# A change to a kernel

A Trainium2 kernel in Tile for eight cores. Each change is traced through the code before it is run; then its result is given, and at the end why.

## The inputs

From the reference program:

~~~python
D_MODEL = 1024
BATCH = 1
SEQ = 256
DEPTH = 1
N_GROUPS = 4
GROUP_WIDTH = D_MODEL // N_GROUPS
HEADS = 4
HEAD_DIM = GROUP_WIDTH // HEADS
GDN_CONV = 4
GDN_CHUNK = 64
HGRN_CHUNK = 16
MOBA_BLOCK = 256
MOBA_TOPK = 3
MOBA_Q_CHUNK = 32
DIFF_DIM = HEAD_DIM // 2
ATTN_Q_BLOCK = 128
NORM_EPS = 1e-6
GDN_COLS = 4 * GROUP_WIDTH + 2 * HEADS
HGRN_COLS = 4 * GROUP_WIDTH
MOBA_COLS = 4 * GROUP_WIDTH
DIFF_COLS = 4 * GROUP_WIDTH
IN_COLS = GDN_COLS + HGRN_COLS + MOBA_COLS + DIFF_COLS
kernel_name = 'hybrid_parallel_heads_gdn_hgrn2_moba_diffattn'
_first_inputs = setup_float32
_narrow_inputs = setup_float32
~~~

The reference program's inputs, by name, type and shape, before any split over the cores:

~~~text
x: bfloat16 [1, 256, 1024]
pre_norm_g: bfloat16 [1, 1024]
post_norm_g: bfloat16 [1, 1024]
w_in: bfloat16 [1, 1024, 4104]
conv_w: bfloat16 [1, 4, 768]
gdn_a_log: bfloat16 [1, 4]
gdn_dt_bias: bfloat16 [1, 4]
gdn_norm_g: bfloat16 [1, 64]
hgrn_lb: bfloat16 [1, 256]
hgrn_norm_g: bfloat16 [1, 64]
diff_lq1: bfloat16 [1, 32]
diff_lk1: bfloat16 [1, 32]
diff_lq2: bfloat16 [1, 32]
diff_lk2: bfloat16 [1, 32]
diff_norm_g: bfloat16 [1, 64]
w_out: bfloat16 [1, 1024, 1024]
~~~

## The kernel

This version passes the check below. Parts that the changes do not touch are left out, as marked.

~~~python
import contextlib
import math
import numpy as np
import ml_dtypes
import concourse.bass as bass
from concourse import mybir
BF = mybir.dt.bfloat16
F16 = mybir.dt.float16
F32 = mybir.dt.float32
U8 = mybir.dt.uint8
ACT = mybir.ActivationFunctionType
ALU = mybir.AluOpType
AX = mybir.AxisListType
EPS = 1e-6
NEG = -30000.0
def input_shard_spec():
    return {}
def _tables():
    i = np.arange(128)
    r, c = i[:, None], i[None, :]
    tri = (r <= c).astype(np.float32)
    sl = (r > c).astype(np.float32)
    def blk(n):
        return (r // n) == (c // n)
    def lvl(n):
        return (blk(2 * n) & ((r // n) % 2 == 0) & ((c // n) % 2 == 1)).astype(np.float32)
    neg_incT = np.where(c >= r, 0.0, NEG)
# ... lines 28 to 43 left out
    core = np.zeros((8, 128, 384), np.float32)
# ... lines 45 to 53 left out
        core[p] = np.concatenate([b0, b1], axis=1)
        small[p, :, 0] = 0.125 if moba else 32 ** -0.5
        small[p, :, 1] = np.where(i < 64, 0.5, -0.5)
    core = np.concatenate([core.astype(ml_dtypes.bfloat16).view(np.uint16), small.view(np.uint16)], axis=2)
    return dict(ty=ty.view(ml_dtypes.bfloat16),
                core=core.view(ml_dtypes.bfloat16))
def kernel(tc, ins, outs):
    nc = tc.nc
    V, S, G, PE = nc.vector, nc.scalar, nc.gpsimd, nc.tensor
    out = outs[0]
    T = _tables()
    dr = {k: nc.inline_tensor(v, name="tab_" + k) for k, v in T.items()}
    pid = nc.partition_id()
    h = pid % 4
    ty = pid // 4
    E = mybir.EngineType
    order = {E.PE, E.Activation, E.DVE, E.SP, E.Pool}
    LNSET, TANHSET = "natural_log_exp_and_others", "exp_and_others"
    def mm(o, l, r, start=True, stop=True):
        return PE.matmul(o, l, r, start=start, stop=stop)
    def weave(main, fill, skip=0):
        for n, _ in enumerate(main):
            if n >= skip:
                next(fill, None)
        for _ in fill:
            pass
    with tc.sbuf_pool(name="sb", bufs=1) as sb:
        def st(shape, dt, name):
            return sb.tile(shape, dt, name=name)
        ident = st([128, 128], BF, "ident")
        xs = st([128, 2, 1024], BF, "xs")
        wa = st([128, 8, 128], BF, "wa")
        wb = st([128, 8, 64], BF, "wb")
        wc = st([128, 8, 192], BF, "wc")
        wd = st([128, 8, 128], BF, "wd")
        wab8 = st([128, 8, 8], BF, "wab8")
        pg8 = st([8, 128], BF, "pg8")
        tyt = st([128, 832], BF, "tyt")
        coret = st([128, 400], BF, "coret")
        cw = st([128, 4], BF, "cw")
        cwv = st([64, 4], BF, "cwv")
        al8 = st([128, 2, 4], BF, "al8")
# ... lines 96 to 106 left out
        gT = st([128, 8], F32, "gT")
        xT = st([128, 8, 256], BF, "xT")
        ss = st([128, 2], F32, "ss")
        rstd = st([128, 2], F32, "rstd")
        junk = st([128, 1024], BF, "junk")
        diag = st([128, 2, 128], F32, "diag")
        rstdB = st([128, 256], F32, "rstdB")
        y1T = [st([64, 128], BF, "y1T%d" % tt) for tt in range(2)]
        y2T = st([64, 256], BF, "y2T")
        bias, small = coret[:, 0:384], coret[:, 384:400].bitcast(F32)
        rstd_b = rstd[:].unsqueeze(2).to_broadcast([128, 2, 64])
        with tc.manual_schedule(engines=order):
# ... lines 119 to 121 left out
            def pt(shape, dt=F32):
                return pools["m"].tile(shape, dt, tag="ps", name="ps")
            def pf(shape, dt=F32):
                return pools["f"].tile(shape, dt, tag="pf", name="pf")
            @contextlib.contextmanager
            def arm_pools(nm):
                with (
                    tc.psum_pool(name="psw" + nm, bufs=5) as pools["m"],
                    tc.psum_pool(name="psf" + nm, bufs=3) as pools["f"],
                ):
                    yield
            xr = ins["x"][0].rearrange("(a p) d -> p a d", p=128)
            wr = ins["w_in"][0].rearrange("(k p) c -> p k c", p=128)
            base1 = 1032 - ty * 1032 + h * 64
            basez = 1800 - ty * 1024 + h * 64
            base2 = 3080 - ty * 1024 + h * 64
            def wload(dst, col):
                nc.sync.dma_start(out=dst, in_=wr[:, :, bass.ds(col, 64)])
            nc.sync.dma_start(out=xs[:, 0], in_=xr[:, 0])
            nc.scalar.dma_start(out=xs[:, 1], in_=xr[:, 1])
            S.preload_act_table_set(LNSET)
            nc.scalar.dma_start(out=pg8[:], in_=ins["pre_norm_g"][0].rearrange("(k p) -> k p", p=128))
            nc.scalar.dma_start(out=wab8[:], in_=wr[:, :, 768:776])
            wload(wa[:, :, 64:128], base1 + 256)
            wload(wa[:, :, 0:64], base1)
            cvr = ins["conv_w"][0].rearrange("j c -> c j")
            nc.sync.dma_start(out=cw[0:64, :], in_=cvr[bass.ds(h * 64, 64), :])
            nc.sync.dma_start(out=cw[64:128, :], in_=cvr[bass.ds(h * 64 + 256, 64), :])
            nc.sync.dma_start(out=tyt[:], in_=dr["ty"][bass.ds(ty, 1)].rearrange("o p c -> (o p) c"))
            nc.sync.dma_start(out=al8[:, 0], in_=ins["gdn_a_log"][0:1, :].to_broadcast([128, 4]))
            nc.sync.dma_start(out=al8[:, 1], in_=ins["gdn_dt_bias"][0:1, :].to_broadcast([128, 4]))
            wload(wb[:], base1 + 512)
            nc.sync.dma_start(out=cwv[:], in_=cvr[bass.ds(h * 64 + 512, 64), :])
            wload(wc[:, :, 64:128], base2 + 512)
            wload(wc[:, :, 0:64], basez)
            wload(wc[:, :, 128:192], base2 + 768)
            for j, n in enumerate(("gdn_norm_g", "hgrn_norm_g", "diff_norm_g")):
                nc.sync.dma_start(out=gains[:, j], in_=ins[n][0].unsqueeze(0).to_broadcast([128, 64]))
            nc.sync.dma_start(out=coret[:], in_=dr["core"][bass.ds(pid, 1)].rearrange("o p c -> (o p) c"))
            wload(wd[:, :, 0:64], base2)
            wload(wd[:, :, 64:128], base2 + 256)
            for j, n in enumerate(("diff_lq1", "diff_lk1", "diff_lq2", "diff_lk2")):
                nc.sync.dma_start(out=lq[:, j], in_=ins[n][0].unsqueeze(0).to_broadcast([128, 32]))
            wor = ins["w_out"][0]
            nc.sync.dma_start(out=wo[0:64, 0], in_=wor[768:1024].rearrange("(q g) n -> q g n", g=4))
            nc.sync.dma_start(out=wo[64:128, 0], in_=wor[512:768].rearrange("(q g) n -> q g n", g=4))
            nc.sync.dma_start(out=wo[0:64, 1], in_=wor[256:512].rearrange("(q g) n -> q g n", g=4))
            nc.sync.dma_start(out=wo[64:128, 1], in_=wor[0:256].rearrange("(q g) n -> q g n", g=4))
            nc.sync.dma_start(out=pg[:], in_=ins["post_norm_g"][0].unsqueeze(0).to_broadcast([128, 1024]))
            V.memset(zer[:], 0.0)
# ... lines 172 to 179 left out
            G.memset(nhalf[:], -0.5)
            def warm(n, ps):
                for _ in range(n):
                    mm(ps[:], zer[:, 0:128], zer[:])
            pw = psx_pool.tile([128, 512], F32, name="pw")
            warm(5, pw)
            psx = []
            for tt in range(2):
                psx.append(psx_pool.tile([128, 8, 128], BF, name="psx%d" % tt))
                for k in range(8):
                    PE.transpose(psx[tt][:, k], xs[:, tt, k * 128:(k + 1) * 128], ident[:])
                if tt == 0:
                    psg = psx_pool.tile([128, 8], BF, name="psg")
                    PE.transpose(psg[:], pg8[:], ident[0:8, 0:8])
                    V.tensor_copy(gT[:], psg[:])
                S.activation(junk[:], xs[:, tt], ACT.Square, accum_out=ss[:, tt:tt + 1])
            warm(4, pw)
            S.activation(rstd[:], ss[:], ACT.Ln, scale=1.0 / 1024, bias=epst[:])
            S.activation(rstd[:], rstd[:], ACT.Exp, scale=-0.5)
            for tt in range(2):
                V.tensor_tensor(
                    xT[:, :, tt * 128:(tt + 1) * 128], psx[tt][:],
                    gT[:].unsqueeze(2).to_broadcast([128, 8, 128]), ALU.mult)
                S.activation(diag[:, tt], ident32[:], ACT.Copy, scale=rstd[:, tt:tt + 1])
            def bcast_rstd():
                psr = pt([128, 256])
                for tt in range(2):
                    mm(psr[:, tt * 128:(tt + 1) * 128], ones32[:], diag[:, tt])
                S.copy(rstdB[:], psr[:])
            def proj_k(ps, w, ks):
                for k in ks:
                    mm(ps[:], w[:, k, :], xT[:, k, :], k == 0, k == 7)
            def gates(gz, gain, v2, nm):
                ps = pf([128, 2, 192])
                for tt in range(2):
                    for k in range(8):
                        mm(ps[:, tt], xT[:, k, tt * 128:(tt + 1) * 128], wc[:, k, :], k == 0, k == 7)
                        if k in (3, 7):
                            yield
                zc = st([128, 2, 2, 64], F32, "zc" + nm)
                for u in range(2):
                    V.tensor_tensor(zc[:, u], ps[:, :, u * 128:u * 128 + 64], rstd_b, ALU.mult)
                th = st([128, 2, 2, 64], F32, "th" + nm)
                S.activation(th[:], zc[:], ACT.Tanh, scale=0.5)
                V.tensor_tensor(v2[:], ps[:, :, 64:128], rstd_b, ALU.mult)
                yield
                for u in range(2):
                    if gain[u] is None:
                        V.scalar_tensor_tensor(gz[:, u], th[:, u], 1.0, zc[:, u], ALU.add, ALU.mult)
                    else:
                        V.scalar_tensor_tensor(zc[:, u], th[:, u], 1.0, zc[:, u], ALU.add, ALU.mult)
                        G.tensor_tensor(gz[:, u], zc[:, u], gain[u].unsqueeze(1).to_broadcast([128, 2, 64]), ALU.mult)
                yield
            def qk2(q, k):
                ps = pf([128, 256])
                for ks in (range(0, 3), range(3, 6), range(6, 8)):
                    proj_k(ps, wd, ks)
                    yield
                V.tensor_tensor(k[:], ps[64:128, :], rstdB[64:128, :], ALU.mult)
                V.scalar_tensor_tensor(q[:], ps[0:64, :], small[0:64, 0:1], rstdB[0:64, :], ALU.mult, ALU.mult)
            def scores(q, k, lo, hi, p, sm, nm):
                ps = pf([128, 384])
                mm(ps[:, 0:128], ident[:], bias[:, 0:128], True, False)
                mm(ps[:, 0:128], q[lo:hi, 0:128], k[lo:hi, 0:128], False, True)
                mm(ps[:, 128:384], ident[:], bias[:, 128:384], True, False)
                mm(ps[:, 128:384], q[lo:hi, 128:256], k[lo:hi, 0:256], False, True)
                yield
                nm_ = st([128, 2], F32, "nmax" + nm)
                V.tensor_reduce(nm_[:, 0:1], ps[:, 0:128], AX.X, ALU.max, negate=True)
                V.tensor_reduce(nm_[:, 1:2], ps[:, 128:384], AX.X, ALU.max, negate=True)
                yield
                S.activation(p[:, 0:128], ps[:, 0:128], ACT.Exp, bias=nm_[:, 0:1], accum_out=sm[:, 0:1])
                S.activation(p[:, 128:384], ps[:, 128:384], ACT.Exp, bias=nm_[:, 1:2], accum_out=sm[:, 1:2])
                yield
                V.reciprocal(sm[:], sm[:])
            def pv(p, v, o, nm):
                pst = pf([128, 3, 128], BF)
                for j in range(3):
                    PE.transpose(pst[:, j], p[:, j * 128:(j + 1) * 128], ident[:])
                yield
                pT = st([128, 3, 128], BF, "pT" + nm)
                S.copy(pT[:], pst[:])
                yield
                mm(o[:, 0], pT[:, 0], v[:, 0])
                mm(o[:, 1], pT[:, 1], v[:, 0], True, False)
                mm(o[:, 1], pT[:, 2], v[:, 1], False, True)
                yield
            def rms(o, so, c, msc, jk):
                S.activation(jk, o, ACT.Square, accum_out=so[:, c])
                S.activation(so[:, c], so[:, c], ACT.Ln, scale=msc if isinstance(msc, float) else msc[:, c], bias=epst[:])
                S.activation(so[:, c], so[:, c], ACT.Exp, scale=-0.5)
            def gdn_arm():
# ... lines 272 to 278 left out
                nna = st([128, 1], F32, "nna")
                gain = st([128, 64], F32, "gainA")
                cqk = st([128, 260], BF, "cqk")
                cv = st([64, 260], BF, "cv")
                sh.update(dwv=dwv, gain=gain, cv=cv)
                w8r = wab8[:].rearrange("p k (j c) -> p k j c", j=2)
                G.tensor_copy(wab[:].unsqueeze(3), w8r[:, :, :, bass.ds(h, 1)])
                G.memset(cqk[:, 0:3], 0.0)
                G.memset(cv[:, 0:3], 0.0)
                G.tensor_tensor(dw[:], ident[:].unsqueeze(1).to_broadcast([128, 4, 128]),
                                cw[:].unsqueeze(2).to_broadcast([128, 4, 128]), ALU.mult)
                G.tensor_copy(sl32[:], sl)
                G.tensor_copy(al32[:].unsqueeze(2), al8[:, :, bass.ds(h, 1)])
                ps = pt([128, 256])
                psab = pf([128, 2, 2])
                for tt in range(2):
                    c = slice(tt * 128, (tt + 1) * 128)
                    for k in range(8):
                        mm(psab[:, tt], xT[:, k, c], wab[:, k, :], k == 0, k == 7)
                    if tt == 1:
                        bcast_rstd()
                    for k in range(8):
                        mm(ps[:, c], wa[:, k, :], xT[:, k, c], k == 0, k == 7)
                ab = st([128, 2, 2], F32, "ab")
                u = st([128, 2], F32, "u")
                pre = st([128, 2], F32, "pre")
                lnp = st([128, 2], F32, "lnp")
                beta = st([128, 2], F32, "beta")
                la = st([128, 2], F32, "la")
                ula = st([128, 2, 128], F32, "ula")
                V.tensor_tensor(ab[:], psab[:], rstd[:].unsqueeze(2).to_broadcast([128, 2, 2]), ALU.mult)
                V.tensor_scalar(u[:], ab[:, :, 0], al32[:, 1:2], None, ALU.add)
                V.scalar_tensor_tensor(pre[:], u[:], -1.0, u[:], ALU.mult, ALU.min)
                S.activation(nna[:], al32[:, 0:1], ACT.Exp)
                S.activation(pre[:], pre[:], ACT.Exp)
                S.activation(lnp[:], pre[:], ACT.Ln, bias=1.0)
                S.preload_act_table_set(TANHSET)
                G.tensor_scalar(nna[:], nna[:], -1.0, None, ALU.mult)
                G.tensor_tensor(dwv[:], ident[0:64, 0:64].unsqueeze(1).to_broadcast([64, 4, 64]),
                                cwv[:].unsqueeze(2).to_broadcast([64, 4, 64]), ALU.mult)
                G.tensor_scalar(gain[:], gains[:, 0], 0.5, None, ALU.mult)
                V.tensor_tensor(cqk[:, 3:259], ps[:], rstdB[:], ALU.mult)
                V.scalar_tensor_tensor(la[:], u[:], 0.0, lnp[:], ALU.max, ALU.add)
                for tt in range(2):
                    V.tensor_scalar(ula[:, tt], tyt[:, 0:128], la[:, tt:tt + 1], nna[:, 0:1], ALU.mult, ALU.mult)
                pc = pt([128, 256])
                for j in range(4):
# ... lines 326 to 328 left out
                    mm(psdt[:, tt], ident[:], neg_inc, True, False)
                    mm(psdt[:, tt], sl32[:], ula[:, tt], False, True)
                mm(psdt[:, 2], ones32[:], ula[:, 1])
                thq = st([128, 256], F32, "thq")
                S.activation(thq[:], pc[:], ACT.Tanh, scale=0.5)
                kq = st([64, 2, 256], BF, "kq")
                V.scalar_tensor_tensor(kq[:, 0], thq[64:128, :], 1.0, pc[64:128, :], ALU.add, ALU.mult)
                kT, qT = kq[:, 0], kq[:, 1]
                kq2 = st([64, 2, 256], BF, "kq2")
                DT = st([128, 3, 128], F16, "DT")
                S.activation(DT[:], psdt[:], ACT.Exp)
                S.activation(kq2[:, 0], kT, ACT.Square)
                S.activation(beta[:], ab[:, :, 1], ACT.Tanh, scale=0.5)
                psG = pt([128, 3, 128])
                pss = pf([128, 2, 2])
                c0, c1 = slice(0, 128), slice(128, 256)
                for tt, c in enumerate((c0, c1)):
                    mm(pss[:, 0, tt:tt + 1], kq2[:, 0, c], onesb[0:64, :])
                mm(psG[:, 0], kT[:, c0], kT[:, c0])
                mm(psG[:, 1], kT[:, c1], kT[:, c1])
                mm(psG[:, 2], kT[:, c0], kT[:, c1])
                D16 = st([128, 2, 128], F16, "D16")
                DL = st([128, 2, 128], F16, "DL")
# ... lines 352 to 360 left out
                V.reciprocal(rk2[:], ssk[:])
                V.scalar_tensor_tensor(nbr2[:], rk2[:], -1.0, beta[:], ALU.mult, ALU.mult)
                def t2(nm, dt=F16):
                    return st([128, 2, 128], dt, nm)
                N1T = t2("N1T")
                for tt in range(2):
                    V.scalar_tensor_tensor(N1T[:, tt], psG[:, tt], nbr2[:, tt:tt + 1], D16[:, tt], ALU.mult, ALU.mult)
                Gs = t2("Gs")
                for tt in range(2):
                    S.activation(Gs[:, tt], psG[:, tt], ACT.Copy, scale=nbr2[:, tt:tt + 1])
                G.tensor_tensor(DL[:], DT[:, 0:2], l16.unsqueeze(1).to_broadcast([128, 2, 128]), ALU.mult)
                def prod(l, r, acc=None, dt=F32):
                    ps = pt([128, 2, 128], dt)
                    for tt in range(2):
                        if dt == F16:
                            PE.transpose(ps[:, tt], l[:, tt], id16)
                            continue
                        if acc is not None:
                            a, b = acc
                            mm(ps[:, tt], id16 if a is None else a[:, tt], id16 if b is None else b[:, tt], True, False)
                        mm(ps[:, tt], l[:, tt], r[:, tt], acc is None, True)
                    return ps
                def ev(nm, ps, eng):
                    t = t2(nm)
                    (S.copy if eng is S else V.tensor_copy)(t[:], ps[:])
                    return t
                yield
                idb = id16.unsqueeze(1).to_broadcast([128, 2, 128])
                N1 = ev("N1", prod(N1T, None, dt=F16), S)
                A0 = t2("A0")
                V.tensor_tensor(A0[:], N1[:], idb, ALU.add)
                V.scalar_tensor_tensor(kq[:, 1], thq[0:64, :], 1.0, pc[0:64, :], ALU.add, ALU.mult)
                G.tensor_tensor(rtk[:], ssk[:], half[:, 0:2], ALU.pow)
                yield
                p1, p2 = prod(N1, N1T), prod(N1T, N1)
                N2T, N2 = ev("N2T", p1, S), ev("N2", p2, V)
                OLT = t2("OLT")
                NT = t2("NT")
                G.tensor_tensor(OLT[:], Gs[:], DL[:], ALU.mult)
                G.tensor_tensor(NT[:], Gs[:], DT[:, 0:2], ALU.mult)
                V.tensor_tensor(br2[:], rk2[:], beta[:], ALU.mult)
                yield
# ... lines 403 to 405 left out
                p1, p2 = prod(N4, N4T), prod(N4T, A1, (None, A1))
                N8T, A2 = ev("N8T", p1, S), ev("A2", p2, V)
                AQ = st([128, 3, 128], BF, "AQ")
                AK = st([128, 128], BF, "AK")
                e2 = DT[:, 0, 127:128]
                V.scalar_tensor_tensor(AK[:], psG[:, 2], e2, DT[:, 2], ALU.mult, ALU.mult)
                yield
                p1, p2 = prod(N8T, A2, (None, A2)), prod(A2, N8T, (A2, None))
                Tm, TT = ev("T16", p1, S), ev("T16T", p2, V)
# ... lines 415 to 420 left out
                W = ev("W0", prod(OLT, Tm), S)
# ... lines 422 to 434 left out
                LR = [(slice(64 * j, 64 * j + 32), slice(64 * j + 32, 64 * j + 64)) for j in range(2)]
                for j, (L, R) in enumerate(LR):
                    for tt in range(2):
                        mm(pW[j][R, tt], NT[L, tt, R], T32[L, tt, L])
                    (S.copy if j else V.tensor_copy)(Wc[R], pW[j][R])
                V.tensor_scalar(qs[:], qs[:], 1.0 / 16, None, ALU.mult)
                V.scalar_tensor_tensor(qs2[:], qs[:], 1.0 / 64, qs[:], ALU.mult, ALU.mult)
                yield
                pU = [pt([128, 2, 2, 32]) for _ in range(2)]
                for j, (L, R) in enumerate(LR):
                    for tt in range(2):
                        mm(pU[j][R, 0, tt], T32T[R, tt, R], Wc[R, tt])
# ... lines 447 to 458 left out
                for tt in range(2):
                    mm(pV2[:, tt], Wd[64:128, tt], T32T[64:128, tt, 64:128])
                S.copy(T32T[0:64, :, 64:128], pV2[:])
                TT = T32T
                yield
                b, gz = sh["b"], sh["gz"]
                G.tensor_tensor(gz[:, 0], gz[:, 0], qs[:].unsqueeze(2).to_broadcast([128, 2, 64]), ALU.mult)
                w = st([128, 2, 64], BF, "w")
                r2 = st([128, 64], BF, "r2")
                y1 = st([128, 2, 64], BF, "y1A")
# ... lines 469 to 489 left out
                V.tensor_copy(y1T[0][:], pst[0][:])
                V.scalar_tensor_tensor(y1[:, 1], psO[1][:], so[:, 1:2], gz[:, 0, 1], ALU.mult, ALU.mult)
                PE.transpose(pst[1][:], y1[:, 1], ident[:])
                V.tensor_copy(y1T[1][:], pst[1][:])
            sh = {}
            def gdn_fill():
                ps = pf([64, 256])
                for ks in (range(0, 3), range(3, 6), range(6, 8)):
                    proj_k(ps, wb, ks)
                    if ks[0] < 6:
                        yield
                V.tensor_tensor(sh["cv"][:, 3:259], ps[:], rstdB[0:64, :], ALU.mult)
                yield
                pc = pf([64, 256])
                for j in range(4):
                    mm(pc[:], sh["dwv"][:, j], sh["cv"][:, j:j + 256], j == 0, j == 3)
                yield
                thv = st([64, 256], F32, "thv")
                S.activation(thv[:], pc[:], ACT.Tanh, scale=0.5)
                yield
                vT = st([64, 256], BF, "vT")
                V.scalar_tensor_tensor(vT[:], thv[:], 1.0, pc[:], ALU.add, ALU.mult)
                gz = sh["gz"] = st([128, 2, 2, 64], F32, "gzA")
                v2 = st([128, 2, 64], BF, "v2A")
                gen = gates(gz, (sh["gain"][:], None), v2, "A")
                next(gen)
                yield
                psv = pf([128, 2, 64], BF)
                for tt in range(2):
                    PE.transpose(psv[:, tt], vT[:, tt * 128:(tt + 1) * 128], ident[0:64, 0:64])
                yield
                b = sh["b"] = st([128, 2, 64], BF, "b")
                V.tensor_tensor(b[:], psv[:], sh["rtk"][:].unsqueeze(2).to_broadcast([128, 2, 64]), ALU.mult)
                yield from gen
                S.preload_act_table_set(LNSET)
                q2 = st([64, 256], BF, "q2A")
                k2 = st([64, 256], BF, "k2A")
                yield from qk2(q2, k2)
                yield
                p = st([128, 384], BF, "pA")
                sm = st([128, 2], F32, "smA")
                yield from scores(q2, k2, 0, 64, p, sm, "A")
                V.tensor_scalar(sm[:], sm[:], 0.5, None, ALU.mult)
                o = pf([128, 2, 64])
                yield from pv(p, v2, o, "A")
                y2 = st([128, 2, 64], BF, "y2A")
                for tt in range(2):
                    V.scalar_tensor_tensor(y2[:, tt], o[:, tt], sm[:, tt:tt + 1], gz[:, 1, tt], ALU.mult, ALU.mult)
                yield
                ps = pf([64, 2, 128], BF)
                for tt in range(2):
                    PE.transpose(ps[:, tt], y2[:, tt], ident[:])
                yield
                S.copy(y2T[:].rearrange("p (a t) -> p a t", a=2), ps[:])
            def hgrn_arm():
                hg, caus = tyt[:, 0:768], tyt[:, 768:832].bitcast(U8)
                g1, g2 = sh["g1"], sh["g2"]
                AT = st([128, 3, 128], BF, "AT")
                G.memset(AT[:], 0.0)
# ... lines 549 to 551 left out
                for tt in range(2):
                    for k in range(8):
                        mm(psf[:, tt], xT[:, k, tt * 128:(tt + 1) * 128], wa[:, k, 64:128], k == 0, k == 7)
                F = st([128, 2, 64], F32, "F")
                V.tensor_tensor(F[:], psf[:], rstd_b, ALU.mult)
                ef = st([128, 2, 64], F32, "ef")
                V.scalar_tensor_tensor(ef[:], F[:], -1.0, F[:], ALU.mult, ALU.min)
                bcast_rstd()
                S.activation(ef[:], ef[:], ACT.Exp)
                S.activation(ef[:], ef[:], ACT.Ln, bias=1.0)
                S.preload_act_table_set(TANHSET)
                psq = pt([128, 256])
                proj_k(psq, wa, range(8))
                cqf = st([128, 256], F32, "cqf")
                V.tensor_tensor(cqf[:], psq[:], rstdB[:], ALU.mult)
                lf = st([128, 2, 64], F32, "lf")
                V.scalar_tensor_tensor(lf[:], F[:], 0.0, ef[:], ALU.min, ALU.subtract)
                lh = st([128, 2, 64], BF, "lh")
                ll = st([128, 2, 64], BF, "ll")
# ... lines 571 to 598 left out
                PL = st([64, 2, 3, 128], BF, "PL")
# ... lines 600 to 655 left out
            def diff_fill():
                gz = sh["gz"] = st([128, 2, 2, 64], F32, "gzB")
                v2 = st([128, 2, 64], BF, "v2B")
                yield from gates(gz, (sh["g1"][:], sh["g2"][:]), v2, "B")
                S.preload_act_table_set(LNSET)
                q2 = st([64, 256], BF, "q2B")
                k2 = st([64, 256], BF, "k2B")
                yield from qk2(q2, k2)
                yield
                lam = st([128, 4], F32, "lam")
                ltmp = st([128, 2, 32], F32, "ltmp")
                for j in range(2):
                    G.tensor_tensor(ltmp[:, j], lq[:, 2 * j], lq[:, 2 * j + 1], ALU.mult)
                V.tensor_reduce(lam[:, 0:2], ltmp[:], AX.X, ALU.add)
                S.activation(lam[:, 0:2], lam[:, 0:2], ACT.Exp)
                V.scalar_tensor_tensor(lam[:, 2:3], lam[:, 0:1], 0.2, lam[:, 1:2], ALU.add, ALU.subtract)
                p1 = st([128, 384], F32, "p1B")
                p2 = st([128, 384], F32, "p2B")
                s1 = st([128, 2], F32, "s1B")
                s2 = st([128, 2], F32, "s2B")
                ga, gb = scores(q2, k2, 0, 32, p1, s1, "B1"), scores(q2, k2, 32, 64, p2, s2, "B2")
                for _ in range(4):
                    next(ga, None)
                    next(gb, None)
                    yield
                c2 = st([128, 2], F32, "c2")
                V.tensor_scalar(c2[:], s2[:], lam[:, 2:3], -1.0, ALU.mult, ALU.mult)
                pd = st([128, 384], BF, "pd")
                for tt, r in ((0, slice(0, 128)), (1, slice(128, 384))):
                    S.activation(p2[:, r], p2[:, r], ACT.Copy, scale=c2[:, tt:tt + 1])
                    V.scalar_tensor_tensor(pd[:, r], p1[:, r], s1[:, tt:tt + 1], p2[:, r], ALU.mult, ALU.add)
                yield
                o = pf([128, 2, 64])
                yield from pv(pd, v2, o, "B")
                y2 = st([128, 2, 64], BF, "y2B")
                so = st([128, 2], F32, "soC")
                jk = st([128, 2, 64], BF, "jkC")
                for tt in range(2):
                    rms(o[:, tt], so, slice(tt, tt + 1), 1.0 / 64, jk[:, tt])
                yield
                for tt in range(2):
                    V.scalar_tensor_tensor(y2[:, tt], o[:, tt], so[:, tt:tt + 1], gz[:, 1, tt], ALU.mult, ALU.mult)
                yield
                ps = pf([64, 2, 128], BF)
                for tt in range(2):
                    PE.transpose(ps[:, tt], y2[:, tt], ident[:])
                yield
                S.copy(y2T[:].rearrange("p (a t) -> p a t", a=2), ps[:])
            psx_cm.__exit__(None, None, None)
            with tc.If(pid < 4) as cmp:
                g1 = sh["g1"] = st([128, 64], F32, "g1B")
                g2 = sh["g2"] = st([128, 64], F32, "g2B")
                G.tensor_scalar(g1[:], gains[:, 1], 0.125, None, ALU.mult)
                G.tensor_scalar(g2[:], gains[:, 2], 0.4, None, ALU.mult)
                with arm_pools("B"):
                    weave(hgrn_arm(), diff_fill())
            with cmp.Else():
                with arm_pools("A"):
                    weave(gdn_arm(), gdn_fill())
        ev2 = st([128, 4, 256], BF, "ev2")
        ev1 = [st([128, 4, 128], BF, "ev1%d" % tt) for tt in range(2)]
        with tc.collective(replica_groups=[list(range(8))], shared_outs=[ev2[:], ev1[0][:], ev1[1][:]], sems=3) as cc:
            n2 = cc.remote_dma_broadcast_einops(
                ev2[:], y2T[:].rearrange_multi_partition("(p g) t -> p g t", g=4), remote_sem=cc.sems[0],
                repeat="R p g t -> S (R p) g t")
            n1 = [cc.remote_dma_broadcast_einops(
# ... lines 722 to 726 left out
        with tc.psum_pool(name="pso", bufs=1) as pso, tc.manual_schedule(engines=order), tc.If(pid < 1):
            acc = [[pso.tile([128, 512], F32, name="acc%d%d" % (tt, nh)) for nh in range(2)] for tt in range(2)]
            so = st([128, 2, 4], F32, "fso")
            pp = st([128, 2, 1024], BF, "fpp")
            fb = st([128, 2, 1024], BF, "fb")
            for tt in range(2):
                for nh in range(2):
                    for g in range(4):
                        mm(acc[tt][nh][:], ev2[:, g, tt * 128:(tt + 1) * 128], wo[:, 0, g, nh * 512:(nh + 1) * 512],
                           g == 0, False)
            for tt in range(2):
                r = [slice(nh * 512, (nh + 1) * 512) for nh in range(2)]
                for nh in range(2):
                    for g in range(4):
# ... lines 741 to 752 left out
~~~

## The check

Each version is built for the chip and then run in the instruction-level simulator with its race detector on. The run must end, and the outputs must be finite and agree with the reference within bounds. A version can fail by a data race, a semaphore race, a deadlock, NaN or inf, wrong values, a read of memory that it has not written, or a refusal by the build. The simulator fills memory that was never written with NaN and refuses most reads of bytes that still belong to an earlier tile. Tile gives a tile its slot at its first write; tiles of one tag take their slots in the order in which the code first writes them, while other ready work may be reordered; a deadlock over slots is found when the kernel is built. The race detector takes semaphore waits and drains, with what follows from them, as order. Queue order serves between TensorE's matmuls and transposes, except in the row-tile case below; on another engine it does not order a compute instruction's write after an earlier compute instruction's read, whatever the distance. It also counts as data races, when nothing orders them, two engines on one PSUM bank and 32-partition quadrant, reads included; two matmuls from different row tiles of one tiling mode into one bank and quadrant; and two Pool instructions in which different Q7 cores both read or both write the same 16 partitions, the cores being counted from each operand's start partition. A wait on an engine's compute instruction covers its earlier compute instructions. Most reads of SBUF or PSUM bytes last written under another tensor's name are refused, padding included.

## Change 1, to the kernel above

~~~diff
--- before.py
+++ after.py
@@ -71,12 +71,24 @@
     LNSET, TANHSET = "natural_log_exp_and_others", "exp_and_others"
     def mm(o, l, r, start=True, stop=True):
         return PE.matmul(o, l, r, start=start, stop=stop)
-    def weave(main, fill, skip=0):
-        for n, _ in enumerate(main):
-            if n >= skip:
+    def weave(main, fill, per, warm):
+        for i, _ in enumerate(main):
+            n, w = per(i)
+            for _ in range(n):
                 next(fill, None)
+            warm(w)
         for _ in fill:
-            pass
+            warm(1)
+    def both(a, b):
+        alive = [a, b]
+        while alive:
+            for g in list(alive):
+                try:
+                    next(g)
+                except StopIteration:
+                    alive.remove(g)
+                else:
+                    yield
     with tc.sbuf_pool(name="sb", bufs=1) as sb:
         def st(shape, dt, name):
             return sb.tile(shape, dt, name=name)
@@ -126,9 +138,11 @@
             @contextlib.contextmanager
             def arm_pools(nm):
                 with (
-                    tc.psum_pool(name="psw" + nm, bufs=5) as pools["m"],
+                    tc.psum_pool(name="psw" + nm, bufs=4) as pools["m"],
                     tc.psum_pool(name="psf" + nm, bufs=3) as pools["f"],
+                    tc.psum_pool(name="psd" + nm, bufs=1) as dpool,
                 ):
+                    pools["d"] = dpool.tile([128, 512], F32, name="pd" + nm)
                     yield
             xr = ins["x"][0].rearrange("(a p) d -> p a d", p=128)
             wr = ins["w_in"][0].rearrange("(k p) c -> p k c", p=128)
@@ -138,28 +152,28 @@
             def wload(dst, col):
                 nc.sync.dma_start(out=dst, in_=wr[:, :, bass.ds(col, 64)])
             nc.sync.dma_start(out=xs[:, 0], in_=xr[:, 0])
-            nc.scalar.dma_start(out=xs[:, 1], in_=xr[:, 1])
+            nc.sync.dma_start(out=xs[:, 1], in_=xr[:, 1])
             S.preload_act_table_set(LNSET)
             nc.scalar.dma_start(out=pg8[:], in_=ins["pre_norm_g"][0].rearrange("(k p) -> k p", p=128))
-            nc.scalar.dma_start(out=wab8[:], in_=wr[:, :, 768:776])
             wload(wa[:, :, 64:128], base1 + 256)
             wload(wa[:, :, 0:64], base1)
+            nc.sync.dma_start(out=wab8[:], in_=wr[:, :, 768:776])
+            nc.sync.dma_start(out=al8[:, 0], in_=ins["gdn_a_log"][0:1, :].to_broadcast([128, 4]))
+            nc.sync.dma_start(out=al8[:, 1], in_=ins["gdn_dt_bias"][0:1, :].to_broadcast([128, 4]))
             cvr = ins["conv_w"][0].rearrange("j c -> c j")
             nc.sync.dma_start(out=cw[0:64, :], in_=cvr[bass.ds(h * 64, 64), :])
             nc.sync.dma_start(out=cw[64:128, :], in_=cvr[bass.ds(h * 64 + 256, 64), :])
             nc.sync.dma_start(out=tyt[:], in_=dr["ty"][bass.ds(ty, 1)].rearrange("o p c -> (o p) c"))
-            nc.sync.dma_start(out=al8[:, 0], in_=ins["gdn_a_log"][0:1, :].to_broadcast([128, 4]))
-            nc.sync.dma_start(out=al8[:, 1], in_=ins["gdn_dt_bias"][0:1, :].to_broadcast([128, 4]))
             wload(wb[:], base1 + 512)
             nc.sync.dma_start(out=cwv[:], in_=cvr[bass.ds(h * 64 + 512, 64), :])
             wload(wc[:, :, 64:128], base2 + 512)
             wload(wc[:, :, 0:64], basez)
             wload(wc[:, :, 128:192], base2 + 768)
+            wload(wd[:, :, 0:64], base2)
+            wload(wd[:, :, 64:128], base2 + 256)
+            nc.sync.dma_start(out=coret[:], in_=dr["core"][bass.ds(pid, 1)].rearrange("o p c -> (o p) c"))
             for j, n in enumerate(("gdn_norm_g", "hgrn_norm_g", "diff_norm_g")):
                 nc.sync.dma_start(out=gains[:, j], in_=ins[n][0].unsqueeze(0).to_broadcast([128, 64]))
-            nc.sync.dma_start(out=coret[:], in_=dr["core"][bass.ds(pid, 1)].rearrange("o p c -> (o p) c"))
-            wload(wd[:, :, 0:64], base2)
-            wload(wd[:, :, 64:128], base2 + 256)
             for j, n in enumerate(("diff_lq1", "diff_lk1", "diff_lq2", "diff_lk2")):
                 nc.sync.dma_start(out=lq[:, j], in_=ins[n][0].unsqueeze(0).to_broadcast([128, 32]))
             wor = ins["w_out"][0]
@@ -182,7 +196,7 @@
                 for _ in range(n):
                     mm(ps[:], zer[:, 0:128], zer[:])
             pw = psx_pool.tile([128, 512], F32, name="pw")
-            warm(5, pw)
+            warm(3, pw)
             psx = []
             for tt in range(2):
                 psx.append(psx_pool.tile([128, 8, 128], BF, name="psx%d" % tt))
@@ -192,20 +206,22 @@
                     psg = psx_pool.tile([128, 8], BF, name="psg")
                     PE.transpose(psg[:], pg8[:], ident[0:8, 0:8])
                     V.tensor_copy(gT[:], psg[:])
+                    warm(1, pw)
                 S.activation(junk[:], xs[:, tt], ACT.Square, accum_out=ss[:, tt:tt + 1])
-            warm(4, pw)
+            warm(3, pw)
             S.activation(rstd[:], ss[:], ACT.Ln, scale=1.0 / 1024, bias=epst[:])
             S.activation(rstd[:], rstd[:], ACT.Exp, scale=-0.5)
             for tt in range(2):
-                V.tensor_tensor(
-                    xT[:, :, tt * 128:(tt + 1) * 128], psx[tt][:],
-                    gT[:].unsqueeze(2).to_broadcast([128, 8, 128]), ALU.mult)
+                for k in (slice(0, 4), slice(4, 8)):
+                    V.tensor_tensor(
+                        xT[:, k, tt * 128:(tt + 1) * 128], psx[tt][:, k],
+                        gT[:, k].unsqueeze(2).to_broadcast([128, 4, 128]), ALU.mult)
                 S.activation(diag[:, tt], ident32[:], ACT.Copy, scale=rstd[:, tt:tt + 1])
             def bcast_rstd():
                 psr = pt([128, 256])
                 for tt in range(2):
                     mm(psr[:, tt * 128:(tt + 1) * 128], ones32[:], diag[:, tt])
-                S.copy(rstdB[:], psr[:])
+                return psr
             def proj_k(ps, w, ks):
                 for k in ks:
                     mm(ps[:], w[:, k, :], xT[:, k, :], k == 0, k == 7)
@@ -283,20 +299,20 @@
                 sh.update(dwv=dwv, gain=gain, cv=cv)
                 w8r = wab8[:].rearrange("p k (j c) -> p k j c", j=2)
                 G.tensor_copy(wab[:].unsqueeze(3), w8r[:, :, :, bass.ds(h, 1)])
+                G.tensor_copy(al32[:].unsqueeze(2), al8[:, :, bass.ds(h, 1)])
                 G.memset(cqk[:, 0:3], 0.0)
                 G.memset(cv[:, 0:3], 0.0)
                 G.tensor_tensor(dw[:], ident[:].unsqueeze(1).to_broadcast([128, 4, 128]),
                                 cw[:].unsqueeze(2).to_broadcast([128, 4, 128]), ALU.mult)
                 G.tensor_copy(sl32[:], sl)
-                G.tensor_copy(al32[:].unsqueeze(2), al8[:, :, bass.ds(h, 1)])
                 ps = pt([128, 256])
                 psab = pf([128, 2, 2])
                 for tt in range(2):
                     c = slice(tt * 128, (tt + 1) * 128)
+                    if tt == 1:
+                        psr = bcast_rstd()
                     for k in range(8):
                         mm(psab[:, tt], xT[:, k, c], wab[:, k, :], k == 0, k == 7)
-                    if tt == 1:
-                        bcast_rstd()
                     for k in range(8):
                         mm(ps[:, c], wa[:, k, :], xT[:, k, c], k == 0, k == 7)
                 ab = st([128, 2, 2], F32, "ab")
@@ -306,19 +322,22 @@
                 beta = st([128, 2], F32, "beta")
                 la = st([128, 2], F32, "la")
                 ula = st([128, 2, 128], F32, "ula")
-                V.tensor_tensor(ab[:], psab[:], rstd[:].unsqueeze(2).to_broadcast([128, 2, 2]), ALU.mult)
-                V.tensor_scalar(u[:], ab[:, :, 0], al32[:, 1:2], None, ALU.add)
-                V.scalar_tensor_tensor(pre[:], u[:], -1.0, u[:], ALU.mult, ALU.min)
                 S.activation(nna[:], al32[:, 0:1], ACT.Exp)
-                S.activation(pre[:], pre[:], ACT.Exp)
+                for tt in range(2):
+                    S.activation(pre[:, tt:tt + 1], psab[:, tt, 0:1], ACT.Abs, scale=rstd[:, tt:tt + 1], bias=al32[:, 1:2])
+                S.activation(pre[:], pre[:], ACT.Exp, scale=-1.0)
                 S.activation(lnp[:], pre[:], ACT.Ln, bias=1.0)
                 S.preload_act_table_set(TANHSET)
+                V.tensor_tensor(ab[:], psab[:], rstd[:].unsqueeze(2).to_broadcast([128, 2, 2]), ALU.mult)
+                V.tensor_scalar(u[:], ab[:, :, 0], al32[:, 1:2], 0.0, ALU.add, ALU.max)
                 G.tensor_scalar(nna[:], nna[:], -1.0, None, ALU.mult)
                 G.tensor_tensor(dwv[:], ident[0:64, 0:64].unsqueeze(1).to_broadcast([64, 4, 64]),
                                 cwv[:].unsqueeze(2).to_broadcast([64, 4, 64]), ALU.mult)
                 G.tensor_scalar(gain[:], gains[:, 0], 0.5, None, ALU.mult)
+                V.tensor_copy(rstdB[:], psr[:])
                 V.tensor_tensor(cqk[:, 3:259], ps[:], rstdB[:], ALU.mult)
-                V.scalar_tensor_tensor(la[:], u[:], 0.0, lnp[:], ALU.max, ALU.add)
+                yield
+                V.tensor_tensor(la[:], u[:], lnp[:], ALU.add)
                 for tt in range(2):
                     V.tensor_scalar(ula[:, tt], tyt[:, 0:128], la[:, tt:tt + 1], nna[:, 0:1], ALU.mult, ALU.mult)
                 pc = pt([128, 256])
@@ -329,16 +348,19 @@
                     mm(psdt[:, tt], ident[:], neg_inc, True, False)
                     mm(psdt[:, tt], sl32[:], ula[:, tt], False, True)
                 mm(psdt[:, 2], ones32[:], ula[:, 1])
+                yield
                 thq = st([128, 256], F32, "thq")
                 S.activation(thq[:], pc[:], ACT.Tanh, scale=0.5)
                 kq = st([64, 2, 256], BF, "kq")
                 V.scalar_tensor_tensor(kq[:, 0], thq[64:128, :], 1.0, pc[64:128, :], ALU.add, ALU.mult)
+                yield
                 kT, qT = kq[:, 0], kq[:, 1]
                 kq2 = st([64, 2, 256], BF, "kq2")
                 DT = st([128, 3, 128], F16, "DT")
                 S.activation(DT[:], psdt[:], ACT.Exp)
                 S.activation(kq2[:, 0], kT, ACT.Square)
                 S.activation(beta[:], ab[:, :, 1], ACT.Tanh, scale=0.5)
+                yield
                 psG = pt([128, 3, 128])
                 pss = pf([128, 2, 2])
                 c0, c1 = slice(0, 128), slice(128, 256)
@@ -365,9 +387,6 @@
                 N1T = t2("N1T")
                 for tt in range(2):
                     V.scalar_tensor_tensor(N1T[:, tt], psG[:, tt], nbr2[:, tt:tt + 1], D16[:, tt], ALU.mult, ALU.mult)
-                Gs = t2("Gs")
-                for tt in range(2):
-                    S.activation(Gs[:, tt], psG[:, tt], ACT.Copy, scale=nbr2[:, tt:tt + 1])
                 G.tensor_tensor(DL[:], DT[:, 0:2], l16.unsqueeze(1).to_broadcast([128, 2, 128]), ALU.mult)
                 def prod(l, r, acc=None, dt=F32):
                     ps = pt([128, 2, 128], dt)
@@ -387,9 +406,15 @@
                 yield
                 idb = id16.unsqueeze(1).to_broadcast([128, 2, 128])
                 N1 = ev("N1", prod(N1T, None, dt=F16), S)
+                Gs = t2("Gs")
+                for tt in range(2):
+                    S.activation(Gs[:, tt], psG[:, tt], ACT.Copy, scale=nbr2[:, tt:tt + 1])
+                AK = st([128, 128], BF, "AK")
+                e2 = DT[:, 0, 127:128]
                 A0 = t2("A0")
                 V.tensor_tensor(A0[:], N1[:], idb, ALU.add)
                 V.scalar_tensor_tensor(kq[:, 1], thq[0:64, :], 1.0, pc[0:64, :], ALU.add, ALU.mult)
+                V.scalar_tensor_tensor(AK[:], psG[:, 2], e2, DT[:, 2], ALU.mult, ALU.mult)
                 G.tensor_tensor(rtk[:], ssk[:], half[:, 0:2], ALU.pow)
                 yield
                 p1, p2 = prod(N1, N1T), prod(N1T, N1)
@@ -406,9 +431,8 @@
                 p1, p2 = prod(N4, N4T), prod(N4T, A1, (None, A1))
                 N8T, A2 = ev("N8T", p1, S), ev("A2", p2, V)
                 AQ = st([128, 3, 128], BF, "AQ")
-                AK = st([128, 128], BF, "AK")
-                e2 = DT[:, 0, 127:128]
-                V.scalar_tensor_tensor(AK[:], psG[:, 2], e2, DT[:, 2], ALU.mult, ALU.mult)
+                b = st([128, 2, 64], BF, "b")
+                G.tensor_tensor(b[:], sh["vt"][:], rtk[:].unsqueeze(2).to_broadcast([128, 2, 64]), ALU.mult)
                 yield
                 p1, p2 = prod(N8T, A2, (None, A2)), prod(A2, N8T, (A2, None))
                 Tm, TT = ev("T16", p1, S), ev("T16T", p2, V)
@@ -461,8 +485,8 @@
                 S.copy(T32T[0:64, :, 64:128], pV2[:])
                 TT = T32T
                 yield
-                b, gz = sh["b"], sh["gz"]
-                G.tensor_tensor(gz[:, 0], gz[:, 0], qs[:].unsqueeze(2).to_broadcast([128, 2, 64]), ALU.mult)
+                gz = sh["gz"]
+                G.tensor_tensor(sh["gz"][:, 0], sh["gz"][:, 0], qs[:].unsqueeze(2).to_broadcast([128, 2, 64]), ALU.mult)
                 w = st([128, 2, 64], BF, "w")
                 r2 = st([128, 64], BF, "r2")
                 y1 = st([128, 2, 64], BF, "y1A")
@@ -492,12 +516,11 @@
                 PE.transpose(pst[1][:], y1[:, 1], ident[:])
                 V.tensor_copy(y1T[1][:], pst[1][:])
             sh = {}
-            def gdn_fill():
+            def gdn_values():
                 ps = pf([64, 256])
                 for ks in (range(0, 3), range(3, 6), range(6, 8)):
                     proj_k(ps, wb, ks)
-                    if ks[0] < 6:
-                        yield
+                    yield
                 V.tensor_tensor(sh["cv"][:, 3:259], ps[:], rstdB[0:64, :], ALU.mult)
                 yield
                 pc = pf([64, 256])
@@ -509,25 +532,25 @@
                 yield
                 vT = st([64, 256], BF, "vT")
                 V.scalar_tensor_tensor(vT[:], thv[:], 1.0, pc[:], ALU.add, ALU.mult)
+                yield
+                psv = pf([128, 2, 64], BF)
+                for tt in range(2):
+                    PE.transpose(psv[:, tt], vT[:, tt * 128:(tt + 1) * 128], ident[0:64, 0:64])
+                yield
+                vt = sh["vt"] = st([128, 2, 64], BF, "vt")
+                V.tensor_copy(vt[:], psv[:])
+            def gates_then_ln(*a):
+                yield from gates(*a)
+                S.preload_act_table_set(LNSET)
+            def gdn_fill():
                 gz = sh["gz"] = st([128, 2, 2, 64], F32, "gzA")
                 v2 = st([128, 2, 64], BF, "v2A")
-                gen = gates(gz, (sh["gain"][:], None), v2, "A")
-                next(gen)
-                yield
-                psv = pf([128, 2, 64], BF)
-                for tt in range(2):
-                    PE.transpose(psv[:, tt], vT[:, tt * 128:(tt + 1) * 128], ident[0:64, 0:64])
-                yield
-                b = sh["b"] = st([128, 2, 64], BF, "b")
-                V.tensor_tensor(b[:], psv[:], sh["rtk"][:].unsqueeze(2).to_broadcast([128, 2, 64]), ALU.mult)
-                yield from gen
-                S.preload_act_table_set(LNSET)
                 q2 = st([64, 256], BF, "q2A")
                 k2 = st([64, 256], BF, "k2A")
-                yield from qk2(q2, k2)
-                yield
                 p = st([128, 384], BF, "pA")
                 sm = st([128, 2], F32, "smA")
+                yield from gdn_values()
+                yield from both(gates_then_ln(gz, (sh["gain"][:], None), v2, "A"), qk2(q2, k2))
                 yield from scores(q2, k2, 0, 64, p, sm, "A")
                 V.tensor_scalar(sm[:], sm[:], 0.5, None, ALU.mult)
                 o = pf([128, 2, 64])
@@ -540,7 +563,9 @@
                 for tt in range(2):
                     PE.transpose(ps[:, tt], y2[:, tt], ident[:])
                 yield
-                S.copy(y2T[:].rearrange("p (a t) -> p a t", a=2), ps[:])
+                y2s = st([64, 2, 128], BF, "y2sA")
+                S.copy(y2s[:], ps[:])
+                G.tensor_copy(y2T[:].rearrange("p (a t) -> p a t", a=2), y2s[:])
             def hgrn_arm():
                 hg, caus = tyt[:, 0:768], tyt[:, 768:832].bitcast(U8)
                 g1, g2 = sh["g1"], sh["g2"]
@@ -555,11 +580,13 @@
                 F = st([128, 2, 64], F32, "F")
                 V.tensor_tensor(F[:], psf[:], rstd_b, ALU.mult)
                 ef = st([128, 2, 64], F32, "ef")
-                V.scalar_tensor_tensor(ef[:], F[:], -1.0, F[:], ALU.mult, ALU.min)
-                bcast_rstd()
-                S.activation(ef[:], ef[:], ACT.Exp)
+                for tt in range(2):
+                    S.activation(ef[:, tt], psf[:, tt], ACT.Abs, scale=rstd[:, tt:tt + 1])
+                S.activation(ef[:], ef[:], ACT.Exp, scale=-1.0)
                 S.activation(ef[:], ef[:], ACT.Ln, bias=1.0)
                 S.preload_act_table_set(TANHSET)
+                psr = bcast_rstd()
+                V.tensor_copy(rstdB[:], psr[:])
                 psq = pt([128, 256])
                 proj_k(psq, wa, range(8))
                 cqf = st([128, 256], F32, "cqf")
@@ -656,12 +683,9 @@
             def diff_fill():
                 gz = sh["gz"] = st([128, 2, 2, 64], F32, "gzB")
                 v2 = st([128, 2, 64], BF, "v2B")
-                yield from gates(gz, (sh["g1"][:], sh["g2"][:]), v2, "B")
-                S.preload_act_table_set(LNSET)
                 q2 = st([64, 256], BF, "q2B")
                 k2 = st([64, 256], BF, "k2B")
-                yield from qk2(q2, k2)
-                yield
+                yield from both(gates_then_ln(gz, (sh["g1"][:], sh["g2"][:]), v2, "B"), qk2(q2, k2))
                 lam = st([128, 4], F32, "lam")
                 ltmp = st([128, 2, 32], F32, "ltmp")
                 for j in range(2):
@@ -700,7 +724,9 @@
                 for tt in range(2):
                     PE.transpose(ps[:, tt], y2[:, tt], ident[:])
                 yield
-                S.copy(y2T[:].rearrange("p (a t) -> p a t", a=2), ps[:])
+                y2s = st([64, 2, 128], BF, "y2sB")
+                S.copy(y2s[:], ps[:])
+                G.tensor_copy(y2T[:].rearrange("p (a t) -> p a t", a=2), y2s[:])
             psx_cm.__exit__(None, None, None)
             with tc.If(pid < 4) as cmp:
                 g1 = sh["g1"] = st([128, 64], F32, "g1B")
@@ -708,10 +734,10 @@
                 G.tensor_scalar(g1[:], gains[:, 1], 0.125, None, ALU.mult)
                 G.tensor_scalar(g2[:], gains[:, 2], 0.4, None, ALU.mult)
                 with arm_pools("B"):
-                    weave(hgrn_arm(), diff_fill())
+                    weave(hgrn_arm(), diff_fill(), lambda i: (2, 0), lambda w: warm(w, pools["d"]))
             with cmp.Else():
                 with arm_pools("A"):
-                    weave(gdn_arm(), gdn_fill())
+                    weave(gdn_arm(), gdn_fill(), lambda i: (2, 0) if i < 4 or i > 11 else (1, 0), lambda w: warm(w, pools["d"]))
         ev2 = st([128, 4, 256], BF, "ev2")
         ev1 = [st([128, 4, 128], BF, "ev1%d" % tt) for tt in range(2)]
         with tc.collective(replica_groups=[list(range(8))], shared_outs=[ev2[:], ev1[0][:], ev1[1][:]], sems=3) as cc:
@@ -729,11 +755,14 @@
             so = st([128, 2, 4], F32, "fso")
             pp = st([128, 2, 1024], BF, "fpp")
             fb = st([128, 2, 1024], BF, "fb")
+            pw = pso.tile([128, 512], F32, name="pw2")
+            warm(4, pw)
             for tt in range(2):
                 for nh in range(2):
                     for g in range(4):
                         mm(acc[tt][nh][:], ev2[:, g, tt * 128:(tt + 1) * 128], wo[:, 0, g, nh * 512:(nh + 1) * 512],
                            g == 0, False)
+            warm(4, pw)
             for tt in range(2):
                 r = [slice(nh * 512, (nh + 1) * 512) for nh in range(2)]
                 for nh in range(2):
~~~

### Trace

1. Hunks in order.
   - `weave` takes `per` and `warm`; a new `both` alternates two generators.
   - `arm_pools`: tag "ps" 5→4 slots, "pf" 3, plus one-bank `pd`.
   - Loads reordered; `xs[:, 1]` and `wab8` move to the sync queue.
   - Warm counts change; `xT` is written in four halves.
   - `bcast_rstd` returns `psr`; the copy to `rstdB` moves to V.
   - gdn: `al32` earlier; ACT Abs replaces the V min; `u` is clamped; four yields are added; `Gs` and `AK` move; `b` comes from `sh["vt"]` on G.
   - Fill: `gdn_values`, `gates_then_ln`, `both`; `y2T` goes through `y2s` and G.
   - hgrn: Abs, and `psr` later. diff: `both`.
   - Tail: `pw2` in `pso`, 4+4 warm matmuls.

2. Banks. An arm holds 4+3+1 = 8 banks, as 5+3 did, and `psx_cm.__exit__` precedes both arms. `pd` is [128, 512] fp32, 2048 bytes, one bank. The printed tail pool is four `acc` plus `pw2`, five. Printed sums fit.

3. Names. `weave`'s `warm` parameter is the lambda, which calls the kernel's `warm(w, pools["d"])`. `warm(0)` issues nothing; leftover fill trips issue one `zer` matmul each into `pd`. `zer` is memset early, start is True, and nobody reads `pd`. The same holds for `pw2`.

4. First writes in gdn. Is `rstdB` written before the fill reads it? `V.tensor_copy(rstdB[:], psr[:])` precedes the new first yield, and the fill reads it at its fourth step. `sh["dwv"]`, `sh["cv"]` and `sh["gain"]` are set before that yield too, and `dwv` and `gain` are filled. The convolution reads at most columns 3..258 of `cv`; 0..2 are memset and 3..258 written. Closed.

5. Fill count in gdn. Steps: 1–3 projections, 4 `cv`, 5 `pc`, 6 `thv`, 7 `vT`, 8 `psv`, 9 the `vt` copy plus gates' first quarter. Then `both` alternates: 10 qk2, 11 gates, 12 qk2, 13 gates, 14 qk2, 15 gates, 16 qk2's two V writes plus gates' `zc`/`th`/`v2`, 17 `gz`, 18 LNSET plus scores. With two steps for i=0..3, 8 are done at i=3; then 9 at i=4, 16 at i=11, 18 at i=12.

6. Does main read `vt` before step 9? Printed yields before the `b` line are those after `cqk`, `psdt`, `kq`, `beta`, `N1T`'s block, `rtk` and `NT`: at least seven, so i=6 and step 11 have run. `V.tensor_copy(vt[:], psv[:])` was traced at i=4. Closed; hidden yields only add margin.

7. Does `G.tensor_tensor(sh["gz"][:, 0], ...)` come before the fill writes `gz`? That needs i=12, thirteen yields. Printed yields before it number ten: the seven above, then after `b`, after `qs2`, and after `TT = T32T`. Three short, so hidden lines matter. The old fill wrote `gz` at its twelfth step: three projection steps (the last with `cv`), `pc`, `thv`, `vT` with gates' first quarter, `psv`, `b` with the second quarter, two quarters, `zc`, `gz`. It ran one step per yield and passed, so the old main had at least twelve yields there. The four added yields make sixteen, against thirteen needed. Closed by count.

8. Tables. LNSET now loads at i=12, after the gates' Tanh at step 16; main's printed Tanh uses (`thq`, `beta`) are much earlier. Abs runs under LNSET; the Trainium skill's page on ScalarE activation LUTs says abs is filler in every set. hgrn: `both` puts `th` at step 8 (i=3) and LNSET at step 10 (i=4). hgrn's own Tanh, if any, is on lines left out; no guess.

9. Arithmetic. |scale·psab + al32| is |u|; Exp with scale −1, then Ln with bias 1, gives ln(1+e^−|u|). `u` becomes max(u, 0), and `la` adds the two: the same softplus. hgrn's `ef` is likewise, and `lf` still uses the unclamped `F`. `rstd` is per token, on partitions, so it is legal as a [128, 1] scale. The bf16 `vt` adds no rounding, since `psv` is bf16 already.

10. "ps" slots at four. In order: `ps`, `psr`, `pc`, perhaps `psdt`, `psG`, N1's product, p1, p2, then the next products. If `psdt` is "ps": `psG` takes `psr`'s slot (freed by the `rstdB` copy) and N1 takes `ps`'s (freed by `cqk`); `psdt`'s, N1's and `pc`'s are all freed by lines before p1, `pc`'s by `kq[:, 1]`, so p1 and p2 find free slots. The last `psG` readers, `Gs` and `AK`, now stand before p1, so that slot is free. If `psdt` is "pf", all four slots are likewise freed by lines before p1. Later printed pairs are evacuated by S and V at once; the final products are partly left out.

11. "pf" slots at three. `psab`, the projection, perhaps `psdt`, the fill's `pc`, `psv`, `pss`, gates, qk2. `psab` is read out before the first yield, the projection at step 4, `pc` at 7, `psv` at 9. Gates and qk2 are both held until step 16, leaving one slot. Scores takes `pss`'s slot; `pst` comes after gates is read. Could main write two "pf" tiles meanwhile? Printed gdn lines show none after `pss`; hidden lines could. In diff both tiles are read by steps 8–9, before `ga` and `gb` write theirs.

12. Orders and conflicts. S and V both read `psab`, `psf` and `psG`, one bank each; Tile serializes same-bank pairs of different engines and generates the waits. Gates and qk2 accumulate in different banks, so alternating first matmuls clear nothing of each other. `psab` and `ps` groups stay whole, with `psr` in its own bank.

13. Pool operands: `vt`, `rtk`, `b`, `y2s` and `y2T` are all SBUF, start at partition 0 and are alike in shape; PSUM is still evacuated by S or V. `y2s` is wholly written by `S.copy` before G reads it, and `y2T` is wholly written before the collective. In hgrn, `rstdB` is written before qk2's step 8 (i=3).

14. Weighing. No printed fault remains. The riskiest new access is main's `gz` multiply, closed by the old twelve yields plus the four new ones; the riskiest structure is four "ps" slots over the lines left out, eased by the earlier `AK` line. Forecast: it should pass, with the residual chance on a slot deadlock in hidden lines.

Verdict before the run: it passes the check (chance of passing: 75 in 100).

### Result

The version passed the check.

## Why change 1 passed

A near version read memory that it had not written, or went out of bounds:

~~~text
concourse.bass_interp.WorkerFailure: Worker process crashed during simulation: 5 (exit code 1), 6 (exit code 1), 7 (exit code 1), 8 (exit code 1)
Worker 5 raised RuntimeError: Attempt to read data for sbuf tensor rtk_662 (id: 117) accessed memory that's uninitialized
(The other workers' errors are in this exception's `raised`, and on stderr.)
~~~

From that version to this one:

~~~diff
--- before.py
+++ after.py
@@ -432,4 +432,6 @@
                 N8T, A2 = ev("N8T", p1, S), ev("A2", p2, V)
                 AQ = st([128, 3, 128], BF, "AQ")
+                b = st([128, 2, 64], BF, "b")
+                G.tensor_tensor(b[:], sh["vt"][:], rtk[:].unsqueeze(2).to_broadcast([128, 2, 64]), ALU.mult)
                 yield
                 p1, p2 = prod(N8T, A2, (None, A2)), prod(A2, N8T, (A2, None))
@@ -462,5 +464,4 @@
                 V.tensor_scalar(qs[:], qs[:], 1.0 / 16, None, ALU.mult)
                 V.scalar_tensor_tensor(qs2[:], qs[:], 1.0 / 64, qs[:], ALU.mult, ALU.mult)
-                G.tensor_tensor(sh["gz"][:, 0], sh["gz"][:, 0], qs[:].unsqueeze(2).to_broadcast([128, 2, 64]), ALU.mult)
                 yield
                 pU = [pt([128, 2, 2, 32]) for _ in range(2)]
@@ -485,5 +486,6 @@
                 TT = T32T
                 yield
-                b, gz = sh["b"], sh["gz"]
+                gz = sh["gz"]
+                G.tensor_tensor(sh["gz"][:, 0], sh["gz"][:, 0], qs[:].unsqueeze(2).to_broadcast([128, 2, 64]), ALU.mult)
                 w = st([128, 2, 64], BF, "w")
                 r2 = st([128, 64], BF, "r2")
@@ -536,6 +538,6 @@
                     PE.transpose(psv[:, tt], vT[:, tt * 128:(tt + 1) * 128], ident[0:64, 0:64])
                 yield
-                b = sh["b"] = st([128, 2, 64], BF, "b")
-                V.tensor_tensor(b[:], psv[:], sh["rtk"][:].unsqueeze(2).to_broadcast([128, 2, 64]), ALU.mult)
+                vt = sh["vt"] = st([128, 2, 64], BF, "vt")
+                V.tensor_copy(vt[:], psv[:])
             def gates_then_ln(*a):
                 yield from gates(*a)
~~~

The easiest break is the multiply by `rtk`. With `per` returning 2 for i below 4, the fill has made 8 steps at i=3, and its ninth, at i=4, ends `gdn_values`. In the near version that step held `V.tensor_tensor(b[:], psv[:], sh["rtk"]...)`. By the printed yields, i=4 is the yield just before `idb`, while `G.tensor_tensor(rtk[:], ssk[:], half[:, 0:2], ALU.pow)` is issued only afterwards. The read therefore came earlier in program order than the write, and Tile by itself does not make a read wait for a later write. The message names `rtk_662` as uninitialized. Workers 5 to 8 are likely the cores of the gdn arm.

Here the ninth step does `V.tensor_copy(vt[:], psv[:])` instead. Main multiplies `vt` by `rtk`, with the `rtk` line earlier in the same generator and `vt` written at i=4, at least two yields before the multiply. The rule comes from the code (generator order) and the check's refusal of unwritten reads.

The `gz` multiply needs the fill's step 17, thus thirteen yields. The old fill implies at least twelve, and four were added.

On a chip. No chip run of this version is shown, and a pass in the simulator leaves that open.

The trace in hindsight. The forecast was right. Step 6 decided most of it: it placed `vt` at i=4 before main's multiply, but passed over `rtk`, the other operand and the reason for the move. Step 14 instead ranked "main's `gz` multiply" riskiest; the message names `rtk`.

Step 4 is false in "reads at most columns 3..258": taps 0 to 3 read columns 0 to 258, all written.

The counts of steps 5 and 7 recompute: 8 steps by i=3, `gz` at step 17, old step 12. Steps 8, 10, 11 and 13 rested partly on left-out lines; the pass settles their slot doubts, since a deadlock over slots is found when the kernel is built, and their `rstdB` doubt for the simulator only.

To carry over. When a change speeds up one of two interleaved generators, recount at which trip each cross-generator read is issued, and check that every operand, not only the newly moved one, is written earlier in program order.
